# A change to a kernel

A Trainium2 kernel in raw Bass. Each change is traced through the code before it is run; then its result is given, and at the end why.

## The inputs

From the reference program:

~~~python
D_MODEL = 1024
BATCH = 1
SEQ = 512
DEPTH = 1
N_META = 16
CHUNK = 64
N_PAD = CHUNK - N_META
GLA_HEADS = 4
GLA_DK = 128
GLA_DV = 256
GLA_KEY = GLA_HEADS * GLA_DK
GLA_VAL = GLA_HEADS * GLA_DV
GATE_RANK = 16
GATE_TAU = 16.0
SSM_WIDTH = D_MODEL
SSM_GROUP = 16
SSM_GROUPS = SSM_WIDTH // SSM_GROUP
SSM_STATE = 64
D_FF = 4 * D_MODEL
EPS = 1e-6
Q_END = GLA_KEY
K_END = Q_END + GLA_KEY
V_END = K_END + GLA_VAL
R_END = V_END + GLA_VAL
A_END = R_END + GATE_RANK
U_END = A_END + SSM_WIDTH
G1_END = U_END + D_MODEL
IN_WIDTH = G1_END + D_MODEL
N_HEADS = 8
QK_NOPE_DIM = 64
QK_ROPE_DIM = 32
V_HEAD_DIM = 64
Q_LORA_RANK = 384
KV_LORA_RANK = 256
ROPE_BASE = 10000.0
Q_BLOCK = 128
QK_DIM = QK_NOPE_DIM + QK_ROPE_DIM
ATTN_WIDTH = N_HEADS * V_HEAD_DIM
CONV_CHANNELS = 512
CONV_KERNEL = 31
N_GROUPS = 4
EXPERTS_PER_GROUP = 8
TOP_K_IN_GROUP = 2
D_EXPERT = 128
IN_COLS = Q_LORA_RANK + KV_LORA_RANK + QK_ROPE_DIM + 2 * CONV_CHANNELS + 2 * D_MODEL
def setup_inputs(seed=0):
    out = dict(first_inputs(seed))
    for name, value in second_inputs(seed + 1).items():
        if name != "x":
            out[name + "_2"] = value
    return out
def setup_inputs(seed=0):
    import zlib
    import numpy as np
    out = dict(_drawn_inputs(seed))
    spreads = {}
    factors = {'a_re': 8.0,
     'b_re': 3.301,
     'b_im': 3.365,
     'c_re': 3.314,
     'c_im': 3.359,
     'b_glu': 4.515,
     'ada_b_2': 5.447,
     'norm1_g_2': 8.0,
     'norm2_g_2': 8.0,
     'q_norm_g_2': 8.0,
     'w_uq_2': 4.716,
     'kv_norm_g_2': 8.0,
     'conv_b_2': 8.0,
     'conv_ln_g_2': 8.0,
     'conv_ln_b_2': 8.0,
     'router_group_b_2': 8.0,
     'router_expert_b_2': 8.0,
     'final_norm_g_2': 2.754}
    for name, (base, spread) in spreads.items():
        noise = np.random.default_rng([zlib.crc32(name.encode()), seed]).standard_normal(out[name].shape)
        drawn = base * np.exp(spread * noise) if base else spread * noise
        out[name] = __import__('jax').numpy.asarray(drawn.astype(out[name].dtype))
    for name, factor in factors.items():
        out[name] = (out[name] * factor).astype(out[name].dtype)
    return out
~~~

## The kernel

This version passes the check below. Parts that the changes do not touch are left out, as marked.

~~~python
from contextlib import ExitStack
import math
import numpy as np
import concourse.bass as bass
from concourse import mybir
F32 = mybir.dt.float32
I32 = mybir.dt.int32
U32 = mybir.dt.uint32
F32R = mybir.dt.float32r
BF16 = mybir.dt.bfloat16
ALU = mybir.AluOpType
ACT = mybir.ActivationFunctionType
# ... lines 13 to 63 left out
ROW = 1024 + 8
# ... lines 65 to 79 left out
    def sig(self, *names):
        self.n += 1
        for name in names:
            self.table[name] = (self.sem, self.n)
        return self.sem, 1
    def own(self):
        return self.sem, self.n
    def end(self, *name):
        self.table[name] = (self.sem, self.n)
    def wait_ge(self, sem, value):
        if value > self.met.get(sem.name, 0):
            self.g.wait_ge(sem, value)
            self.met[sem.name] = value
class Banks:
    def __init__(self, banks):
        self.banks, self.place = banks, {}
# ... lines 96 to 100 left out
        before = self.tenant.get(i)
# ... lines 102 to 110 left out
    def at(self, *tile):
        return self.banks[self.place[tile]][:, :]
def program(nc, W, wmoe, mcst, vecs, cst, xT, wal, wgu, bc, rw, posr, posc, xslot, yslot, prep, bbar, ushuf, yshuf, out):
    ctx = ExitStack()
    with ctx:
        MUL, ADD, SUB, MAX = ALU.mult, ALU.add, ALU.subtract, ALU.max
        def semaphore(name):
            return ctx.enter_context(nc.semaphore(name))
        pe_done, act_done, dve_done, pool_done = [semaphore(n) for n in ("pe_done", "act_done", "dve_done", "pool_done")]
        ring_landed = [semaphore(f"ring_landed{i}") for i in range(RING)]
        slot_landed = [semaphore(f"slot_landed{i}") for i in range(RING + 3)]
        block_landed = [semaphore(f"block_landed{i}") for i in range(2)]
# ... lines 123 to 141 left out
        def at(*name):
            if not counted:
                return values.get(name, (pe_done, 0))
            return values[name]
# ... lines 146 to 149 left out
        banks = Banks([ctx.enter_context(nc.psum_tensor(f"bank{i}", [128, 512], F32)) for i in range(8)])
# ... lines 151 to 177 left out
        zt = tile("zeros", 36376, ROW)
# ... lines 179 to 184 left out
        dc, S, SC = tile("chunk_decay", 4288, 2, 9), tile("gla_state", 33808, 8, 256), tile("gla_scores", 35856, 2, 512)
# ... lines 186 to 191 left out
        own = tile("own_group", 4744, 8)
# ... lines 193 to 234 left out
        LT, L, HT = tile("logits_t", 10688, 512), tile("logits", 11200, 4, 36), tile("h_tokens", 11344, 4, ROW)
# ... lines 236 to 238 left out
        XS = tile("block", 0, 2, ROW)
# ... lines 240 to 242 left out
        YS, PD = tile("block_out", 6160, 2, 512), tile("hidden", 7184, 2, 512)
# ... lines 244 to 268 left out
        def b16(a):
            return a.unsqueeze(2).to_broadcast([128, 32, 16])
        def bc_(a, n):
            return a.unsqueeze(2).to_broadcast([128, 4, n])
# ... lines 273 to 289 left out
        def tensor(g):
# ... lines 291 to 536 left out
            def spread_scale(name):
                b = fresh(name, "scale")
                p.wait_ge(*at("inverse", name))
                for m in range(4):
                    t = mm(b[:, 128 * m:128 * m + 128], rt4[:, m:m + 1].to_broadcast([128, 128]), ident, True, True)
                t.then_inc(*p.sig((name, "scale")))
                banks.close(name, "scale")
# ... lines 544 to 732 left out
            def pick_block():
# ... lines 734 to 743 left out
                b = fresh("shares")
                p.wait_ge(*at("token_weights"))
                for m in range(4):
                    t = mm(b[:, 0:8], OH[:, m, :], HT[:, m, 1024:ROW], m == 0, m == 3)
                t.then_inc(*p.sig(("shares",)))
                banks.close("shares")
            def turn_block(n):
                for hf in range(2):
                    b = fresh("xt", n, hf)
                    p.wait_ge(block_landed[n % 2], 16 * ((n + 1) // 2))
                    for k in range(4):
                        t = g.transpose(b[:, 128 * k:128 * k + 128], XS[:, n % 2, 512 * hf + 128 * k:512 * hf + 128 * k + 128], ident)
                    t.then_inc(*p.sig(("xt", n, hf)))
                    banks.close("xt", n, hf)
            def gate_up(n, pr, kh):
# ... lines 759 to 762 left out
                b = fresh("gu", n, pr) if kh == 0 else banks.at("gu", n, pr)
# ... lines 764 to 766 left out
                t.then_inc(*p.sig(("gu", n, pr), ("part_used", c), ("xt_read", n)))
                if kh:
                    banks.close("gu", n, pr)
            def turn_hidden(n, pr):
                b = fresh("th", n, pr)
                p.wait_ge(*at("hidden", n, pr))
# ... lines 773 to 806 left out
        def scalar(g):
            a = Tally(g, act_done, values)
            def high(n):
# ... lines 810 to 812 left out
                g.activation(wst[:, side(n), 0, :], ringt[:, n % RING, :], ACT.Copy).then_inc(*a.sig(("high", n)))
# ... lines 814 to 817 left out
            def copies(name, i, per, cuts, out_of, scale=None):
                for j in range(per * i, per * i + per):
                    for c in range(cuts):
                        a.wait_ge(*at(name, j, c))
                        b, o = banks.at(name, j, c), out_of(j, c)
                        if scale is None:
                            g.activation(o, b[:, 0:o.shape[1]], ACT.Copy).then_inc(*a.sig(("free", name, j, c), (name + "_out", j, c)))
                        else:
                            g.activation(o, b[:, 0:o.shape[1]], ACT.Copy, scale=scale).then_inc(*a.sig(("free", name, j, c), (name + "_out", j, c)))
# ... lines 827 to 830 left out
            def root(name, o, dim, w):
                b = banks.at(*name)
                a.wait_ge(*at(*name))
                g.activation(o, b[:, 0:w], ACT.Sqrt, scale=1.0 / dim, bias=eps).then_inc(*a.sig(("free", *name), ("root", *name)))
# ... lines 835 to 843 left out
            for k in range(8):
                a.wait_ge(*at("xn_value", k))
                g.activation(xnh[:, k, :], HT0[:, k, :], ACT.Copy).then_inc(*a.sig(("xn_high", k)))
            a.wait_ge(wal_landed, 16)
            g.activation(walh, walt, ACT.Copy).then_inc(*a.sig(("wal_high",)))
# ... lines 849 to 854 left out
            g.activation(rho8, mag, ACT.Exp, scale=8.0).then_inc(*a.sig(("rho8",)))
# ... lines 856 to 865 left out
            def v_out(half):
                for m in range(5):
# ... lines 868 to 870 left out
                    g.activation(o, b if m < 4 else b[0:16, :], ACT.Copy).then_inc(*a.sig(("free", "v", half, m), ("v_out", half, m)))
# ... lines 872 to 877 left out
            for h in range(4):
                a.wait_ge(*at("gate_abs", h, 1))
                g.activation(e1[:, h, :], e1[:, h, :], ACT.Exp, scale=-1.0).then_inc(*a.sig(("gate_exp", h)))
# ... lines 881 to 885 left out
            def decays(h):
# ... lines 887 to 890 left out
                g.activation(QK[:, 2 * z, :], ex0, ACT.Exp, scale=sc).then_inc(*a.sig())
                g.activation(QK[:, 2 * z + 1, :], ex0, ACT.Exp, scale=-sc).then_inc(*a.sig())
                g.activation(ex2, cs[:, 16:NT], ACT.Exp, scale=sc).then_inc(*a.sig())
                a.wait_ge(*at("out_decay", h))
                g.activation(ex1, ex1, ACT.Exp, scale=sc).then_inc(*a.sig())
                g.activation(dc[:, z, 1:9], chunks(cs[:, 16:NT])[:, :, 63], ACT.Exp, scale=sc).then_inc(*a.sig(("decayed", h)))
            def u_out(i):
# ... lines 898 to 900 left out
                for j in (2 * i, 2 * i + 1):
                    for c in range(2):
                        a.wait_ge(*at("u", j, c))
                        o = U[:, j, :, 33 * c:33 * c + 33].rearrange("p s c -> p c s")
                        g.activation(o, in_chunks(banks.at("u", j, c)[:, 0:264]), ACT.Copy).then_inc(*a.sig(("free", "u", j, c), ("u_out", j, c)))
                    a.wait_ge(*a.own())
                    g.dma_start(ushuf[j].rearrange("s p c -> p s c"), U[:, j, :, :]).then_inc(u_stored, 16)
            def gate_r(i):
                for j in (2 * i, 2 * i + 1):
# ... lines 910 to 917 left out
                    g.activation(rt[2 * z + 1], b, ACT.Copy).then_inc(*a.sig(("free", "r", j, 0), ("r_out", j)))
# ... lines 919 to 931 left out
            for h in range(4):
# ... lines 933 to 936 left out
                g.activation(kst, banks.at("kst", h).rearrange("p (a m) -> p a m", a=4), ACT.Copy).then_inc(*a.sig(("free", "kst", h)))
                a.wait_ge(*at("ksm", h))
                g.activation(ksm[0:16, :], banks.at("ksm", h)[0:16, 0:128], ACT.Copy).then_inc(*a.sig(("free", "ksm", h), ("k_meta", h)))
# ... lines 940 to 954 left out
            def spread(cb):
# ... lines 956 to 960 left out
                for k in range(2):
                    for e in range(2):
                        r = slice(64 * e, 64 * e + 64)
                        x = BB[r, k, 64 * cb:64 * cb + 64].rearrange("p (q h) -> p q h", q=4)
                        g.activation(BZ2[r, :, 128 * k + e:128 * k + e + 121:8], x, ACT.Copy, scale=1.0 - 2 * k).then_inc(*a.sig(("b_spread", cb)))
            def moduli(cb):
                if cb > 1:
                    a.wait_ge(*at("scanned", cb - 2))
                g.activation(RHO[:, cb % 2, :, 1:65], rho8[:, 4 * cb:4 * cb + 4].unsqueeze(2).to_broadcast([128, 4, 64]), ACT.Copy).then_inc(
                    *a.sig(("moduli", cb)))
            def weights_turned(cb):
                for k in range(2):
                    a.wait_ge(*at("gt", cb, k))
                    g.activation(GT[:, cb % 2, k, :], banks.at("gt", cb, k), ACT.Copy).then_inc(*a.sig(("free", "gt", cb, k), ("g_turned", cb, k)))
            def toeplitz(cb):
# ... lines 976 to 979 left out
                for k in range(8):
                    g.activation(o[:, :, k], banks.at("kt", cb)[:, 0:128], ACT.Copy, scale=own[:, k:k + 1]).then_inc(
                        *a.sig(("free", "kt", cb), ("toeplitz", cb)))
            def across_out(cb):
# ... lines 984 to 986 left out
                for e in range(2):
                    a.wait_ge(*at("across", cb, e))
                    g.activation(YA[z][:, e::2, :], banks.at("across", cb, e)[:, 0:256].rearrange("p (q c) -> p q c", q=4), ACT.Copy).then_inc(
# ... lines 990 to 992 left out
            def gelu_square(cb):
                a.wait_ge(*at("y", cb))
                g.activation(YB[cb % 2], U[:, cb, :, 2:66], ACT.Square, scale=math.sqrt(0.044715)).then_inc(*a.sig(("gelu_square", cb)))
            def gelu_sigmoid(cb):
                a.wait_ge(*at("gelu_cube", cb))
                g.activation(YB[cb % 2], YB[cb % 2], ACT.Sigmoid, scale=2 * math.sqrt(2 / math.pi)).then_inc(*a.sig(("gelu_sig", cb)))
# ... lines 999 to 1025 left out
            def mixed_high(lo):
                for k in range(lo, lo + 4):
                    g.activation(in_chunks(gh[:, k, :]), by_token(k), ACT.Copy).then_inc(*a.sig(("g_high", k)))
# ... lines 1029 to 1032 left out
            for i in range(1, 4):
# ... lines 1034 to 1038 left out
                if i == 2:
                    a.wait_ge(*at("end", "ssm", "dve"))
                    a.wait_ge(*at("r_gated", 7))
                    for k in range(8):
                        g.activation(oh[:, k, :], O[:, k, :], ACT.Copy).then_inc(*a.sig(("o_high", k)))
# ... lines 1044 to 1054 left out
            for i in range(4):
                next_high("glua", i)
                next_high("glub", i)
                for j in (2 * i, 2 * i + 1):
# ... lines 1059 to 1066 left out
                    g.activation(mh[:, j, :], SZ[:, j, :], ACT.Copy).then_inc(*a.sig(("m_high", j)))
# ... lines 1068 to 1084 left out
            def root_by_token(name):
                a.wait_ge(*at(name))
                g.activation(rt4, banks.at(name)[:, 0:4], ACT.Sqrt, scale=1.0 / 1024, bias=eps).then_inc(*a.sig(("free", name), ("root", name)))
# ... lines 1088 to 1090 left out
            for i in range(4):
# ... lines 1092 to 1094 left out
                for j in (2 * i, 2 * i + 1):
# ... lines 1096 to 1098 left out
                    g.activation(Z[:, j, :], b, ACT.Copy).then_inc(*a.sig(("free", "wo", j, 0), ("wo_out", j)))
            root_by_token("mix_post")
            a.wait_ge(*at("end", "wo", "pe"))
            for k in range(8):
                a.wait_ge(*at("ffn_pre", "x", k))
                g.activation(hh[:, k, :], X[:, k, :], ACT.Identity, scale=vec("g_ffn_pre")[:, k:k + 1]).then_inc(*a.sig(("h_high", k)))
# ... lines 1105 to 1107 left out
            for hf in range(2):
# ... lines 1109 to 1117 left out
                for i in range(8):
# ... lines 1119 to 1121 left out
                    for j in (i - 1, i):
                        if hf == 0:
                            a.wait_ge(*at("f2", 0, j))
                            g.activation(Z[:, j, :], banks.at("f2", 0, j), ACT.Copy).then_inc(*a.sig(("free", "f2", 0, j), ("f2_half", j)))
# ... lines 1126 to 1141 left out
            def conv_gate(i):
                next_high("cin", i)
                for j in (2 * i, 2 * i + 1):
                    a.wait_ge(*at("cin", j, 0))
                    b = banks.at("cin", j, 0)
                    if j < 4:
                        g.activation(CA[:, j, :], b, ACT.Copy).then_inc(*a.sig(("free", "cin", j, 0), ("cin_out", j)))
# ... lines 1149 to 1162 left out
            for i in range(3):
                next_high("lat", i)
                for j in (2 * i, 2 * i + 1):
                    if j < 5:
                        a.wait_ge(*at("lat", j, 0))
                        g.activation(LAT[:, j, :], banks.at("lat", j, 0), ACT.Copy).then_inc(*a.sig(("free", "lat", j, 0), ("lat_out", j)))
# ... lines 1169 to 1178 left out
            for name, lo, n, h in (("q_ms", 0, 3, qlh), ("kv_ms", 3, 2, kvh)):
# ... lines 1180 to 1184 left out
                for k in range(n):
                    a.wait_ge(*at("lat_value", lo + k))
                    g.activation(h[:, k, :], LAT[:, lo + k, :], ACT.Copy).then_inc(*a.sig(("lat_high", lo + k)))
# ... lines 1188 to 1194 left out
            for i in range(2):
                next_high("uq", i)
                for h in range(4 * i, 4 * i + 4):
                    a.wait_ge(*at("uq", h, 0))
                    g.activation(QH[0:64, h, :], banks.at("uq", h, 0)[0:64, :], ACT.Copy).then_inc(*a.sig(("uq_out", h)))
            next_high("kv", 0)
            for h in range(8):
                a.wait_ge(*at("kh", h))
                g.activation(KH[0:64, h, :], banks.at("kh", h)[0:64, :], ACT.Copy).then_inc(*a.sig(("free", "kh", h), ("kh_ready",)))
# ... lines 1204 to 1209 left out
            for m in range(4):
                a.wait_ge(*at("v2", m))
                g.activation(V2[:, m, :], banks.at("v2", m), ACT.Copy).then_inc(*a.sig(("free", "v2", m), ("v2_ready",)))
            a.wait_ge(*at("end", "heads", "pe"))
            for h in range(8):
                for kb in range(4):
# ... lines 1216 to 1218 left out
                    g.activation(PT[kb], banks.at("pt", h, kb), ACT.Copy).then_inc(*a.sig(("free", "pt", h, kb), ("probs_t", h)))
                if h < 7:
                    soften(h + 1)
                if h % 2:
                    a.wait_ge(*at("attended", h))
                    g.activation(ath[:, h // 2, :], banks.at("pv", h // 2), ACT.Copy).then_inc(*a.sig(("at_high", h // 2)))
# ... lines 1225 to 1236 left out
            a.wait_ge(*at("end", "attention", "pe"))
            for c in range(4):
                a.wait_ge(*at("conv_silu", c))
                g.activation(cvh[:, c, :], CO[:, c, :], ACT.Copy).then_inc(*a.sig(("cv_high", c)))
            for i in range(2):
                next_high("oa", i)
            for i in range(2):
                next_high("oc", i)
                for j in range(4 * i, 4 * i + 4):
                    a.wait_ge(*at("mixed2", j))
                    g.activation(m2h[:, j, :], GA[:, j, :], ACT.Copy).then_inc(*a.sig(("m2_high", j)))
            for i in range(4):
                if i < 3:
                    next_high("wo2", i)
                if i == 3:
                    root_table()
                for j in (2 * i, 2 * i + 1):
                    a.wait_ge(*at("x2", j))
                    square_to_add("moe_pre", j, X[:, j, :])
            a.wait_ge(*at("end", "mix2", "pe"))
            def rows_out(r, hf):
                a.wait_ge(*at("rows", r, hf))
                g.activation(ROWS[:, r, 512 * hf:512 * hf + 512], banks.at("rows", r, hf), ACT.Copy).then_inc(
                    *a.sig(("free", "rows", r, hf), ("rows_out", r)))
            rows_out(0, 0)
            rows_out(0, 1)
            root_by_token("moe_pre")
            rows_out(1, 0)
            for k in range(8):
                a.wait_ge(*at("hb_value", k))
                g.activation(HB[:, k, :], HB[:, k, :], ACT.Identity, bias=ada[3][:, k:k + 1]).then_inc(*a.sig(("hb", k)))
                if k == 1:
                    rows_out(1, 1)
            def tokens(name, o, m):
                for hf in range(2):
                    a.wait_ge(*at(name, m, hf))
                    g.activation(o[:, m, 512 * hf:512 * hf + 512], banks.at(name, m, hf), ACT.Copy).then_inc(
                        *a.sig(("free", name, m, hf), (name + "_out", m)))
            a.wait_ge(*at("end", "mix2", "dve"))
            tokens("xtk", XTK, 0)
            a.wait_ge(*a.own())
            g.activation(small[:, 40:41], eps, ACT.Exp).then_inc(*a.sig())
            for m in range(4):
                tokens("ht", HT, m)
            tokens("xtk", XTK, 1)
            a.wait_ge(*at("exp_in"))
            g.activation(RO["eg"], RO["eg"], ACT.Exp).then_inc(*a.sig())
            g.activation(RO["exx"], RO["exx"], ACT.Exp).then_inc(*a.sig(("exps",)))
            tokens("xtk", XTK, 2)
            tokens("xtk", XTK, 3)
            a.end("end", "routing", "act")
            def part(c):
                y = c % NP
                a.wait_ge(slot_landed[c % NS], 16 * (c // NS + 1))
                if c >= NP:
                    a.wait_ge(*at("part_used", c - NP))
                elif c < 2:
                    a.wait_ge(*at("used", SPL[-2 + c] if len(SPL) % 2 == 0 else SPL[-1 - c]))
                    a.wait_ge(*at("used", SPL[-1]))
                else:
                    a.wait_ge(*at("end", "routing", "pe"))
                    a.wait_ge(*at("end", "routing", "dve"))
                g.activation(parts[y][:, 0, :], slots[c % NS], ACT.Copy).then_inc(*a.sig(("part_high", c)))
            def turn_block(n):
                z = n % 2
                for hf in range(2):
                    a.wait_ge(*at("xt", n, hf))
                    if n > 1:
                        a.wait_ge(*at("xt_read", n - 2))
                    g.activation(XH[z][:, 4 * hf:4 * hf + 4, :], banks.at("xt", n, hf).rearrange("p (k m) -> p k m", k=4), ACT.Copy).then_inc(
                        *a.sig(("xt_high", n, hf)))
            def turn_hidden(n, pr):
                a.wait_ge(*at("th", n, pr))
                if n or pr > 1:
                    a.wait_ge(*at("th_read", *((n, pr - 2) if pr > 1 else (n - 1, pr + 2))))
                g.activation(TH[:, pr % 2, :], banks.at("th", n, pr)[:, 0:256], ACT.Copy).then_inc(*a.sig(("th_high", n, pr)))
            def gate(n, pr):
                d = PD[:, pr % 2, :].rearrange("p (x e m) -> p x e m", x=2, e=2)
                gu = banks.at("gu", n, pr).rearrange("p (e x m) -> p e x m", e=2, x=2)
                a.wait_ge(*at("gu", n, pr))
# ... lines 1317 to 1322 stand in the diff
                    part(upto[0])
                    upto[0] += 1
            part(0)
            part(1)
            upto[0] = 2
            turn_block(0)
            for n in range(NB):
                for pr in range(4):
                    parts_for(PLACE[n, "ex", 2 * pr])
                    before = (n, pr - 1) if pr else (n - 1, 3)
                    if pr or n:
                        turn_hidden(*before)
                    parts_for(PLACE[n, "ex", 2 * pr + 1])
                    gate(n, pr)
                    if pr or n:
                        parts_for(PLACE[before[0], "dn", before[1]])
                    if pr == 2 and n < NB - 1:
                        turn_block(n + 1)
            turn_hidden(NB - 1, 3)
            for m in range(4):
                c = ss[:, m:m + 1]
                a.wait_ge(*at("y_added", m))
                g.activation(XTK[:, m, :], HT[:, m, 0:1024], ACT.Square, accum_out=c).then_inc(*a.sig())
                a.wait_ge(*a.own())
                g.activation(c, c, ACT.Sqrt, scale=1.0 / 1024, bias=eps).then_inc(*a.sig(("y_root", m)))
        def low(t, g, n):
            t.wait_ge(*at("high", n))
            hi = wst[:, side(n), 0, :].bitcast(F32)
            g.tensor_tensor(wst[:, side(n), 1, :], ringt[:, n % RING, :], hi, SUB).then_inc(*t.sig(("low", n), ("released", n)))
        def vector(g):
            v = Tally(g, dve_done, values)
            def next_low(name, i):
                k = ORDER[UNIT[name, i]] + 1
                if k < len(SPL) and SPL[k] not in POOL_LOW:
                    low(v, g, SPL[k])
            def inverse(o, *need):
                v.wait_ge(*at(*need))
                g.reciprocal(o, o).then_inc(*v.sig(("inverse", *need)))
            def scaled(k, o, x, gain, inv, name):
                v.wait_ge(*inv)
                g.scalar_tensor_tensor(out=o, in0=x, scalar=gain, in1=rs, op0=MUL, op1=MUL).then_inc(*v.sig((name, k)))
            low(v, g, 0)
            inverse(rst[:, 512:NT], "root", "ms", 1)
            inverse(rst[:, 0:512], "root", "ms", 0)
            v.wait_ge(vecs_landed, 16)
            v.wait_ge(*v.own())
            for k in range(9):
                if k < 8:
                    v.wait_ge(x_landed[k // 2], 16)
                    g.scalar_tensor_tensor(out=HT0[:, k, :], in0=HT0[:, k, :], scalar=vec("g_mix_pre")[:, k:k + 1], in1=rst,
                                           op0=MUL, op1=MUL).then_inc(*v.sig(("xn_value", k)))
                if k % 2:
                    v.wait_ge(*at("xn_high", k - 1))
                    g.tensor_tensor(xnl[:, k - 1, :], HT0[:, k - 1, :], xnh[:, k - 1, :].bitcast(F32), SUB).then_inc(*v.sig(("xn", k - 1)))
            v.wait_ge(*at("wal_high"))
            g.tensor_tensor(wall, walt, walh.bitcast(F32), SUB).then_inc(*v.sig(("wal",)))
            def alow_out():
                for h, (lo, hi) in enumerate(HALVES):
                    v.wait_ge(*at("alow", h))
                    g.tensor_copy(alow[0:16, lo:hi], banks.at("alow", h)[0:16, 0:hi - lo]).then_inc(*v.sig(("free", "alow", h), ("a_low",)))
            def reduce_angle(r, theta, n):
                g.tensor_scalar(n, theta, 1.0 / (2 * math.pi), MAGIC, MUL, ADD).then_inc(*v.sig())
                v.wait_ge(*v.own())
                g.tensor_scalar(n, n, -MAGIC, None, ADD).then_inc(*v.sig())
                v.wait_ge(*v.own())
                g.scalar_tensor_tensor(out=r, in0=n, scalar=-C1, in1=theta, op0=MUL, op1=ADD).then_inc(*v.sig())
                v.wait_ge(*v.own())
                g.scalar_tensor_tensor(out=r, in0=n, scalar=-C2, in1=r, op0=MUL, op1=ADD).then_inc(*v.sig())
                v.wait_ge(*v.own())
                g.scalar_tensor_tensor(out=r, in0=n, scalar=-C3, in1=r, op0=MUL, op1=ADD).then_inc(*v.sig())
                v.wait_ge(*v.own())
            def product(o, x, y):
                n = o.shape[1]
                t = [tE[:, k, 0:32 * n].rearrange("p (n g) -> p n g", g=32) for k in range(4)]
                v.wait_ge(*v.own())
                g.tensor_tensor(t[0], x[:, :, 0, :], y[:, :, 0, :], MUL).then_inc(*v.sig())
                g.tensor_tensor(t[1], x[:, :, 1, :], y[:, :, 1, :], MUL).then_inc(*v.sig())
                g.tensor_tensor(t[2], x[:, :, 0, :], y[:, :, 1, :], MUL).then_inc(*v.sig())
                g.tensor_tensor(t[3], x[:, :, 1, :], y[:, :, 0, :], MUL).then_inc(*v.sig())
                v.wait_ge(*v.own())
# ... lines 1403 to 1415 left out
            def phasors(x):
                product(x[:, 2:3], x[:, 1:2], x[:, 1:2])
                product(x[:, 3:5], x[:, 1:3], x[:, 2:3].to_broadcast([128, 2, 2, 32]))
                product(x[:, 5:9], x[:, 1:5], x[:, 4:5].to_broadcast([128, 4, 2, 32]))
            def turns(cb):
# ... lines 1421 to 1424 left out
                xa = [EA[:, :, k, gs].rearrange("p a q -> p q a").unsqueeze(3).to_broadcast([128, 4, 9, 8]) for k in range(2)]
                xb = [EB[:, 0:8, k, gs].rearrange("p b q -> p q b").unsqueeze(2).to_broadcast([128, 4, 9, 8]) for k in range(2)]
# ... lines 1427 to 1434 left out
            def weights_out(cb):
                z = cb % 2
                gs = slice(4 * cb, 4 * cb + 4)
                pw = [PW[:, :, k, gs].rearrange("p j g -> p g j").unsqueeze(3).to_broadcast([128, 4, 9, 16]) for k in range(2)]
                c_r, c_i = [x[:, gs, :].unsqueeze(2).to_broadcast([128, 4, 9, 16]) for x in (cr, ci)]
# ... lines 1440 to 1503 left out
            def decays(h):
# ... lines 1505 to 1516 left out
                g.tensor_tensor(chunks(ex0), cx, cx[:, :, 32:33].to_broadcast([128, 8, 64]), SUB).then_inc(*v.sig(("in_decay", h)))
                g.tensor_tensor(chunks(ex1[:, 16:NT]), cx[:, :, 63:64].to_broadcast([128, 8, 64]), cx, SUB).then_inc(*v.sig())
                g.tensor_tensor(ex1[:, 0:16], cs[:, 15:16].to_broadcast([128, 16]), cs[:, 0:16], SUB).then_inc(*v.sig(("out_decay", h)))
            def scale(h):
# ... lines 1521 to 1579 left out
            scale(0)
            next_low("u", 0)
            weights_out(5)
            for h in range(4):
# ... lines 1584 to 1616 left out
                if h < 3:
# ... lines 1618 to 1620 left out
                    scale(h + 1)
# ... lines 1622 to 1631 left out
            def weights_in(cb):
                if cb:
                    v.wait_ge(*at("gt", cb - 1, 1))
                pw = [PW[:, 7::-1, k, 4 * cb:4 * cb + 4].rearrange("p j g -> p g j").unsqueeze(3).to_broadcast([128, 4, 8, 16])
                      for k in range(2)]
                bb = [BB[:, k, 64 * cb:64 * cb + 64].rearrange("p (g h) -> p g h", h=16).unsqueeze(2).to_broadcast([128, 4, 8, 16])
# ... lines 1638 to 1645 left out
            def scan(cb):
# ... lines 1647 to 1654 left out
                g.tensor_tensor(t[2], s[0], e[:, 1], MUL).then_inc(*v.sig(("free", "sx", cb, 0)))
                v.wait_ge(*at("sx", cb, 1))
                g.tensor_tensor(t[1], s[1], e[:, 1], MUL).then_inc(*v.sig())
                g.tensor_tensor(t[3], s[1], e[:, 0], MUL).then_inc(*v.sig(("free", "sx", cb, 1)))
# ... lines 1659 to 1671 left out
                turn = [e[:, k:k + 1, :, 1:65].to_broadcast([128, 2, 4, 64]) for k in range(2)]
# ... lines 1673 to 1767 left out
            def residual(name, after, gain, then=None):
                inverse_by_token(after)
                scale = banks.at(after, "scale")
                v.wait_ge(*at(after, "scale"))
                for k in range(10):
# ... lines 1773 to 1777 left out
                    if k < 8:
                        if name == "ffn_pre":
                            v.wait_ge(*at("wo_out", k))
                        g.scalar_tensor_tensor(out=Z[:, k, :], in0=Z[:, k, :], scalar=gain[:, k:k + 1], in1=scale, op0=MUL, op1=MUL).then_inc(
                            *v.sig((name, "z", k), ("free", after, "scale")))
# ... lines 1783 to 1859 left out
            v.wait_ge(*at("attn_pre", "scale"))
            for k in range(9):
                if k < 8:
                    v.wait_ge(*at("attn_pre", "x", k))
                    g.scalar_tensor_tensor(out=mt[:, k, :], in0=X[:, k, :], scalar=g1[:, k:k + 1], in1=banks.at("attn_pre", "scale"),
                                           op0=MUL, op1=MUL).then_inc(*v.sig(("h2_value", k), ("free", "attn_pre", "scale")))
# ... lines 1866 to 2023 left out
            v.wait_ge(*at("moe_pre", "scale"))
            for k in range(8):
                g.scalar_tensor_tensor(out=HB[:, k, :], in0=X[:, k, :], scalar=g2[:, k:k + 1], in1=banks.at("moe_pre", "scale"), op0=MUL, op1=MUL).then_inc(
                    *v.sig(("hb_value", k), ("free", "moe_pre", "scale")))
            v.wait_ge(*at("logits"))
            g.tensor_copy(LT[0:36, :], banks.at("logits")[0:36, :]).then_inc(*v.sig(("free", "logits"), ("lt",)))
            rbv = vec("rb").unsqueeze(1).to_broadcast([128, 4, 36])
            v.wait_ge(*at("logits_t"))
            g.tensor_tensor(L, banks.at("logits_t")[:, 0:144].rearrange("p (m c) -> p m c", m=4), rbv, ADD).then_inc(*v.sig(("free", "logits_t")))
            def first_max(oh_, x, m, n, rev, *name):
# ... lines 2034 to 2036 left out
                g.tensor_tensor(oh_, oh_, rev.unsqueeze(1).to_broadcast([128, 4, n]), MUL).then_inc(*v.sig())
# ... lines 2038 to 2054 left out
            ng = rk[:, 7, :]
            v.wait_ge(*v.own())
            g.tensor_scalar(nb, ng, 0.0, None, ALU.is_gt).then_inc(*v.sig())
            for lim in (128.0, 256.0, 384.0):
                v.wait_ge(*v.own())
                g.scalar_tensor_tensor(out=nb, in0=ng, scalar=lim, in1=nb, op0=ALU.is_gt, op1=ADD).then_inc(*v.sig())
            g.memset(s4[:, 0:1], 0.0).then_inc(*v.sig())
            for q in range(3):
                v.wait_ge(*v.own())
                g.tensor_tensor(s4[:, q + 1:q + 2], s4[:, q:q + 1], nb[:, q:q + 1], ADD).then_inc(*v.sig())
            blk, off, mult = MCT[:, 152:152 + NB], MCT[:, 128:140], MCT[:, 140:152]
            v.wait_ge(route_landed, 32)
            v.wait_ge(*v.own())
            g.tensor_scalar(bgr, blk, s4[:, 1:2], None, ALU.is_ge).then_inc(*v.sig())
            for q in (2, 3):
                v.wait_ge(*v.own())
                g.scalar_tensor_tensor(out=bgr, in0=blk, scalar=s4[:, q:q + 1], in1=bgr, op0=ALU.is_ge, op1=ADD).then_inc(*v.sig())
            v.wait_ge(*v.own())
            g.tensor_tensor(ixf, bgr.unsqueeze(2).to_broadcast([128, NB, 12]), mult.unsqueeze(1).to_broadcast([128, NB, 12]), MUL).then_inc(*v.sig())
            v.wait_ge(*v.own())
            g.tensor_tensor(ixf, ixf, off.unsqueeze(1).to_broadcast([128, NB, 12]), ADD).then_inc(*v.sig())
            v.wait_ge(*v.own())
            g.tensor_copy(IX[:, 4:4 + NB * 12], ixf.rearrange("p b u -> p (b u)")).then_inc(*v.sig(("weight_rows",)))
            g.tensor_scalar(RO["s128"], s4, 128.0, None, MUL).then_inc(*v.sig())
            v.wait_ge(*v.own())
            g.tensor_tensor(rk[:, 0:4, :], rk[:, 0:4, :], RO["s128"].unsqueeze(1).to_broadcast([128, 4, 4]), ADD).then_inc(*v.sig())
            v.wait_ge(*v.own())
            g.tensor_tensor(rk[:, 0:4, :], rk[:, 0:4, :], og_, MUL).then_inc(*v.sig())
            v.wait_ge(*v.own())
            g.tensor_reduce(RO["sl"], rk[:, 0:4, :], AX, ADD).then_inc(*v.sig())
            v.wait_ge(*v.own())
            g.tensor_copy(IX[:, 0:4], RO["sl"]).then_inc(*v.sig(("token_rows",)))
            v.wait_ge(iota_landed, 16)
            for m in range(4):
                g.tensor_scalar(OH[:, m, :], iota, RO["sl"][:, m:m + 1], None, ALU.is_equal).then_inc(*v.sig(("slot_hot",)))
            g.tensor_tensor(RO["tmp4"], LE, og_.unsqueeze(2).to_broadcast([128, 4, 8, 4]), MUL).then_inc(*v.sig())
            v.wait_ge(*v.own())
            g.tensor_reduce(es, RO["tmp4"], AX, ADD).then_inc(*v.sig())
            v.wait_ge(*v.own())
            g.tensor_reduce(RO["m1"], es, AX, MAX).then_inc(*v.sig())
            v.wait_ge(*v.own())
            g.tensor_tensor(exx, es, bc_(RO["m1"], 8), SUB).then_inc(*v.sig(("exp_in",)))
            first_max(o1, es, RO["m1"], 8, con("rev8"))
            v.wait_ge(*v.own())
            g.scalar_tensor_tensor(out=es2, in0=o1, scalar=BIG, in1=es, op0=MUL, op1=ADD).then_inc(*v.sig())
            v.wait_ge(*v.own())
            g.tensor_reduce(RO["m2"], es2, AX, MAX).then_inc(*v.sig())
            first_max(o2, es2, RO["m2"], 8, con("rev8"))
            v.wait_ge(*v.own())
            g.tensor_tensor(o1, o1, o2, ADD).then_inc(*v.sig())
            v.wait_ge(*v.own())
            v.wait_ge(*at("exps"))
            g.tensor_tensor(wn, exx, o1, MUL).then_inc(*v.sig())
            g.tensor_reduce(RO["sg"], eg, AX, ADD).then_inc(*v.sig())
            v.wait_ge(*v.own())
            g.reciprocal(RO["gv"], RO["sg"]).then_inc(*v.sig())
            g.tensor_reduce(RO["sw"], wn, AX, ADD).then_inc(*v.sig())
            v.wait_ge(*v.own())
            g.reciprocal(RO["sw"], RO["sw"]).then_inc(*v.sig())
            v.wait_ge(*v.own())
            g.tensor_tensor(RO["sw"], RO["sw"], RO["gv"], MUL).then_inc(*v.sig())
            v.wait_ge(*v.own())
            g.tensor_tensor(wn, wn, bc_(RO["sw"], 8), MUL).then_inc(*v.sig())
            v.wait_ge(*v.own())
            g.tensor_copy(HT[:, :, 1024:ROW], wn).then_inc(*v.sig(("token_weights",)))
            v.end("end", "routing", "dve")
            def part(c):
                y = c % NP
                v.wait_ge(*at("part_high", c))
                g.tensor_tensor(parts[y][:, 1, :], slots[c % NS], parts[y][:, 0, :].bitcast(F32), SUB).then_inc(*v.sig(("part", c)))
            def turn_block(n):
                z = n % 2
                for hf in range(2):
                    v.wait_ge(*at("xt_high", n, hf))
                    k = slice(4 * hf, 4 * hf + 4)
                    b = banks.at("xt", n, hf).rearrange("p (k m) -> p k m", k=4)
                    g.tensor_tensor(XL[z][:, k, :], b, XH[z][:, k, :].bitcast(F32), SUB).then_inc(*v.sig(("free", "xt", n, hf), ("xt_split", n, hf)))
            def turn_hidden(n, pr):
                z = pr % 2
                v.wait_ge(*at("th_high", n, pr))
# ... lines 2135 to 2150 stand in the diff
                    v.wait_ge(*at("rows_out", 0))
                    if n:
                        v.wait_ge(y_stored, 16 * n)
                    g.tensor_tensor(YS[:, hf, :], banks.at("y", n, hf), ROWS[:, 0, 512 * hf:512 * hf + 512], MUL).then_inc(
                        *v.sig(("free", "y", n, hf), ("y_out", n)))
            upto = [0]
            def parts_for(c):
                while upto[0] < min(c + NP, NG):
                    part(upto[0])
                    upto[0] += 1
            part(0)
            turn_block(0)
# ... lines 2163 to 2169 stand in the diff
                    parts_for(PLACE[n, "ex", 2 * pr])
                    before = (n, pr - 1) if pr else (n - 1, 3)
                    if pr or n:
                        turn_hidden(*before)
                    parts_for(PLACE[n, "ex", 2 * pr + 1])
                    hidden(n, pr)
                    if pr or n:
                        parts_for(PLACE[before[0], "dn", before[1]])
                        if before[1] == 3:
                            block_out(before[0])
                    if pr == 2 and n < NB - 1:
                        turn_block(n + 1)
            turn_hidden(NB - 1, 3)
            block_out(NB - 1)
            v.wait_ge(*at("rows_out", 1))
            def finish(m):
                y = HT[:, m, 0:1024]
                v.wait_ge(*at("y_root", m))
                g.reciprocal(ss[:, 4 + m:5 + m], ss[:, m:m + 1]).then_inc(*v.sig())
                v.wait_ge(*v.own())
                g.scalar_tensor_tensor(out=y, in0=y, scalar=ss[:, 4 + m:5 + m], in1=ROWS[:, 1, :], op0=MUL, op1=MUL).then_inc(*v.sig(("out", "rows", m)))
            for m in range(4):
                v.wait_ge(back_landed[m], 16)
                v.wait_ge(*at("xtk_out", 3))
                g.tensor_tensor(HT[:, m, 0:1024], HT[:, m, 0:1024], XTK[:, m, :], ADD).then_inc(*v.sig(("y_added", m)))
                if m:
                    finish(m - 1)
            finish(3)
        def gpsimd(g):
            q = Tally(g, pool_done, values)
            def next_low(name, i):
                k = ORDER[UNIT[name, i]] + 1
                if k < len(SPL) and SPL[k] in POOL_LOW:
                    q.wait_ge(*q.own())
                    low(q, g, SPL[k])
            def gate_r(i):
                for j in (2 * i, 2 * i + 1):
                    z = j % 2
                    q.wait_ge(*at("r_out", j))
                    q.wait_ge(*at("head", j // 2, j % 2))
                    q.wait_ge(*q.own())
                    g.tensor_tensor(rt[2 * z], rt[2 * z], rt[2 * z + 1], MUL).then_inc(*q.sig())
                    q.wait_ge(*q.own())
                    g.tensor_tensor(O[:, j, :], O[:, j, :], rt[2 * z], MUL).then_inc(*q.sig(("r_gated", j)))
            for k in (1, 3, 5, 7):
                q.wait_ge(*at("xn_high", k))
                q.wait_ge(*q.own())
                g.tensor_tensor(xnl[:, k, :], HT0[:, k, :], xnh[:, k, :].bitcast(F32), SUB).then_inc(*q.sig(("xn", k)))
            q.wait_ge(*q.own())
            g.memset(zt, 0.0).then_inc(*q.sig(("zeros",)))
            q.wait_ge(slots_cleared, 16 * NB)
            def store_turns(cb):
                q.wait_ge(*at("turns", cb))
                g.dma_start(prep[cb][:, 1152:PREP], TU[cb % 2].rearrange("p k x -> p (k x)")).then_inc(turn_stored[cb % 2], 16)
            def store_weights(cb):
                q.wait_ge(*at("weights_out", cb))
                g.dma_start(prep[cb][:, 0:1152], WO[cb % 2].rearrange("p k x -> p (k x)")).then_inc(weights_stored[cb % 2], 16)
            for cb in range(4):
                store_turns(cb)
            for cb in range(3):
                store_weights(cb)
            for cb in range(4, 8):
                store_turns(cb)
            for z in range(2):
                q.wait_ge(turn_stored[z], 64)
            g.memset(SC, 0.0).then_inc(*q.sig(("scores_zero",)))
            store_weights(3)
            store_weights(4)
            q.wait_ge(*at("parameters"))
            g.dma_start(bbar, BC[:, 0:2, :].rearrange("p k x -> p (k x)")).then_inc(bbar_stored, 16)
            for cb in range(5, 8):
                store_weights(cb)
            gate_r(0)
            q.wait_ge(*at("end", "gla", "pe"))
            q.wait_ge(*at("end", "gla", "act"))
            q.wait_ge(*at("end", "gla", "dve"))
            q.wait_ge(*q.own())
            g.memset(RHO[:, :, :, 0:1], 0.0).then_inc(*q.sig())
            g.memset(BZ2, 0.0).then_inc(*q.sig(("spread_zero",)))
            gate_r(1)
# ... lines 2250 to 2276 left out
            g.tensor_copy(KH[64:96, :, :], kpe[64:96, :].unsqueeze(1).to_broadcast([32, 8, 512])).then_inc(*q.sig(("kpe_ready",)))
# ... lines 2278 to 2310 left out
        def sync(g):
# ... lines 2312 to 2383 left out
            def load_block(n):
                if n > 1:
                    s.wait_ge(*at("hidden", n - 2, 3))
                g.dma_start(XS[:, n % 2, :], xslot[128 * n:128 * n + 128, :]).then_inc(block_landed[n % 2], 16)
# ... lines 2388 to 2401 left out
        for engine in (tensor, scalar, vector, gpsimd, sync):
# ... lines 2403 to 2435 left out
    own = p[:, None] % 8 == np.arange(8)[None, :]
# ... lines 2437 to 2492 left out
def kernel(**inputs):
# ... lines 2494 to 2499 left out
    args["xslot"] = nc.dram_tensor("xslot", (128 * NB, ROW), F32, kind="Internal").ap()
# ... lines 2501 to 2509 left out
~~~

## The check

Each version is built for the chip and then run in the instruction-level simulator with its race detector on. The run must end, and the outputs must be finite and agree with the reference within bounds. A version can fail by a data race, a semaphore race, a deadlock, NaN or inf, wrong values, a read of memory that it has not written, or a refusal by the build. The simulator fills memory that was never written with NaN and refuses most reads of bytes that still belong to an earlier tile.

## Change 1, to the kernel above

~~~diff
--- before.py
+++ after.py
@@ -1317,6 +1317,13 @@
                 if n or pr > 1:
                     a.wait_ge(*at("th", *((n, pr - 2) if pr > 1 else (n - 1, pr + 2))))
                 g.activation(d[:, 0], gu[:, :, 0, :], ACT.Sigmoid).then_inc(*a.sig(("gate_sig", n, pr)))
+                if n:
+                    a.wait_ge(block_landed[n % 2], 16 * ((n + 1) // 2))
+                else:
+                    a.wait_ge(*at("shares_in"))
+                for e in range(2):
+                    c = XS[:, n % 2, 1024 + 2 * pr + e:1025 + 2 * pr + e]
+                    g.activation(d[:, 1, e, :], gu[:, e, 1, :], ACT.Copy, scale=c).then_inc(*a.sig(("share_up", n, pr)))
             upto = [0]
             def parts_for(c):
                 while upto[0] < min(c + NP, NG):
@@ -2135,16 +2142,12 @@
                 g.tensor_tensor(TL[:, z, :], banks.at("th", n, pr)[:, 0:256], TH[:, z, :].bitcast(F32), SUB).then_inc(
                     *v.sig(("free", "th", n, pr), ("th_split", n, pr)))
             def hidden(n, pr):
-                z = n % 2
                 d = PD[:, pr % 2, :].rearrange("p (x e m) -> p x e m", x=2, e=2)
                 gu = banks.at("gu", n, pr).rearrange("p (e x m) -> p e x m", e=2, x=2)
-                c = XS[:, z, 1024 + 2 * pr:1026 + 2 * pr].unsqueeze(2).to_broadcast([128, 2, 128])
-                v.wait_ge(*at("gate_sig", n, pr))
+                v.wait_ge(*at("share_up", n, pr))
                 g.tensor_tensor(d[:, 0], d[:, 0], gu[:, :, 0, :], MUL).then_inc(*v.sig())
                 v.wait_ge(*v.own())
-                g.tensor_tensor(d[:, 0], d[:, 0], gu[:, :, 1, :], MUL).then_inc(*v.sig(("free", "gu", n, pr)))
-                v.wait_ge(*v.own())
-                g.tensor_tensor(d[:, 0], d[:, 0], c, MUL).then_inc(*v.sig(("hidden", n, pr)))
+                g.tensor_tensor(d[:, 0], d[:, 0], d[:, 1], MUL).then_inc(*v.sig(("free", "gu", n, pr), ("hidden", n, pr)))
             def block_out(n):
                 for hf in range(2):
                     v.wait_ge(*at("y", n, hf))
@@ -2163,7 +2166,7 @@
             part(1)
             upto[0] = 2
             v.wait_ge(*at("shares"))
-            g.tensor_copy(XS[:, 0, 1024:ROW], banks.at("shares")[:, 0:8]).then_inc(*v.sig(("free", "shares")))
+            g.tensor_copy(XS[:, 0, 1024:ROW], banks.at("shares")[:, 0:8]).then_inc(*v.sig(("free", "shares"), ("shares_in",)))
             v.wait_ge(*v.own())
             for n in range(NB):
                 for pr in range(4):
~~~

### Trace

1. The diff, hunk by hunk.
- Hunk 1, scalar `gate(n, pr)`: adds a wait on `block_landed[n % 2]` for n > 0 or on `shares_in` for n = 0. Adds two Copy activations that read PSUM `gu[:, e, 1, :]`, take `XS[:, n % 2, 1024 + 2*pr + e]` as scale, write `d[:, 1, e, :]` in `PD`, and signal `share_up` on `act_done`.
- Hunk 2, vector `hidden(n, pr)`: the wait moves from `gate_sig` to `share_up`. Three multiplies become two. The last reads `d[:, 1]` and carries both `("free", "gu", n, pr)` and `("hidden", n, pr)`. The vector read of `XS` is gone.
- Hunk 3, vector: the copy of bank `shares` into `XS[:, 0, 1024:ROW]` also signals `shares_in` on `dve_done`.

2. Shapes and columns. `PD[:, z, :]` holds 512 columns, split as x=2, e=2, m=128. `d[:, 0]` is columns 0..255 and `d[:, 1, e, :]` is columns 256+128e..383+128e. The bank is split e, x, m, so `gu[:, e, 1, :]` is columns 128..255 for e=0 and 384..511 for e=1. Both sides are [128, 128].
The scale column is 1024 for pr=0, e=0, 1028 for pr=2, e=0, and 1031 for pr=3, e=1. `ROW` is 1032, so the slice `1031:1032` is inside the row. The old slice `1024 + 2*pr:1026 + 2*pr` paired the same column with the same e.

3. Operand legality. The Trainium skill, "ScalarE: Activation LUTs", states that scale may be a [128,1] per-partition pointer operand, and `c` has that shape in SBUF. ScalarE may read PSUM. The last vector multiply has two SBUF inputs from one tile, both starting at partition 0, so they share a quadrant. No memory, bank or semaphore is added.

4. Values. Old: ((sigmoid(g)·g)·u)·c. New: (sigmoid(g)·g)·(u·c). Only the rounding order differs, in fp32.

5. Who writes the scale columns for n = 0? The vector copy from bank `shares` writes `XS[:, 0, 1024:ROW]`, and it now carries `shares_in`. `gate(0, pr)` waits on that value before each read, which orders the read after the write.
Can this wait close a cycle? Before the copy the vector engine runs `part(0)`, `turn_block(0)`, `part(1)`. These need `part_high` 0 and 1 and `xt_high` (0, hf), which scalar issues in `part(0)`, `part(1)`, `turn_block(0)` before its loop. The copy also needs `shares`, which needs `token_weights` from the vector routing, earlier still. Nothing there depends on `gate(0, 0)`.
Scalar runs `parts_for` before `gate(0, 0)`, waiting on `part_used` and slot loads. Those waits are unchanged and stand above the new one.

6. Is `16 * ((n + 1) // 2)` on `block_landed[n % 2]` the right count for n > 0? The values are: n=1, semaphore 1, 16; n=2, semaphore 0, 16; n=3, semaphore 1, 32; n=4, semaphore 0, 32.
Semaphore 0 at 16 for block 2 would be wrong if block 0 also arrived by `load_block`. The tensor `turn_block` waits `16 * ((n + 1) // 2)`, which is 0 for n=0, and `pick_block` with the `shares` copy builds block 0 on chip. So block 2 is the first load on semaphore 0, and 16 is its full count. The calls of `load_block` are left out.
Could a later load help to meet the wait? The next increment of `block_landed[n % 2]` comes from `load_block(n + 2)`, which waits `("hidden", n, 3)`. That follows `share_up` (n, 3), which follows every scalar wait for block n. Each wait value is met by one DMA only, and the later DMA is now ordered behind the new waits. The `met` table drops the repeats for pr = 1..3.

7. Can `load_block(n + 2)` overwrite `XS[:, n % 2, :]` under the scalar reads? The chain is `share_up` (n, 3), then the vector wait, the first multiply, `v.wait_ge(*v.own())`, the second multiply, `hidden` (n, 3), and the sync wait.
`sig` overwrites the table entry, so `share_up` (n, pr) names the e=1 activation. Every scalar instruction shown increments `act_done` by one on completion, so that value is reached only when all earlier ones are counted, e=0 and pr = 0..2 included. For block 0, the copy of hunk 3 precedes `hidden(0, 3)` in the same count, so load 2 is also behind it.

8. The new region `d[:, 1]`: who writes before the read? Scalar writes both halves in `gate(n, pr)`, and vector reads them after `share_up` (n, pr). All 256 columns are written on every trip.
Can the write of trip (n, pr) overtake the vector read from two trips earlier in the same `pr % 2` slot? `gate` waits `("th", n, pr - 2)` or `("th", n - 1, pr + 2)`. The tensor `turn_hidden` signals `th` after `p.wait_ge(*at("hidden", n, pr))`, and `hidden` rides on the multiply that reads `d[:, 1]`. For (0, 2) the wait is `th` (0, 0); for (1, 0) it is `th` (0, 2); for (NB-1, 3) it is `th` (NB-1, 1). Each matches the slot.

9. First trips (0, 0) and (0, 1): do these bytes still serve an earlier tile? `PD` starts at 7184 and spans 2·512 words, to 8208. The new writes cover 7440..7696 and 7952..8208, inside the declared tile, and `YS` ends at 6160 + 1024 = 7184, below it. The printed old code touched only `d[:, 0]`, so these words are newly used.
`parts_for` runs `part(c)` with c ≥ 2 before the first gate when NP > 2, waiting for `end routing` of tensor and vector. `shares_in` also puts the write behind all vector routing work and behind the `shares` matmul. The layout lines 236 to 268 are mostly left out, so a live overlap with another tile can be neither shown nor excluded.

10. PSUM bank `gu` (n, pr). Scalar reads it three times, all after `a.wait_ge(*at("gu", n, pr))`. Vector reads it once, after `share_up`. The Trainium skill, "PSUM — Partial Sum Buffer", warns that a ScalarE read and a VectorE read of one bank collide even on disjoint columns. Had the vector wait stayed on `gate_sig`, the Copy reads would overlap the vector read. The wait on `share_up` separates them.
The `free` signal is on the second multiply, after the own-wait covering the first, so the tensor engine reuses the bank after all four reads.

11. Neighbours and removed waits. The Sigmoid writes `d[:, 0]` and the Copies write disjoint columns; none reads another's output, so no scalar own-wait is needed. Copy is in every table set. The removed `gate_sig` wait is implied by `share_up`, a higher `act_done` value. The removed own-wait guarded the removed multiply. The first multiply's write of `d[:, 0]` is still ordered before the second by the remaining `v.wait_ge(*v.own())`.
`share_up` and `shares_in` are looked up through `at`, which returns a default until counted; the two-pass driver is left out.

12. Weighing. No printed line gives a race, a cycle, an illegal operand or a changed value. The riskiest new access is the scalar read of `XS` scale columns against the DMA loads: it is closed in front by the `block_landed` and `shares_in` waits, and behind by `s.wait_ge(*at("hidden", n - 2, 3))` through `share_up`. The remaining doubt is the unseen layout under `d[:, 1]`. The version is expected to pass.

Verdict before the run: it passes the check (chance of passing: 88 in 100).

### Result

The version passed the check. It also gave the right result on a Trainium2 chip.

## Why change 1 passed

A near version failed with a data race:

~~~text
PsumBankConflict: PSUM bank conflict (core 0): DVE READ(bank0) and the earlier Activation READ(bank0) both use PSUM bank 0, partitions 0-31, and nothing orders them: the earlier instruction is Activation instruction #760 and engine DVE is only synchronized with Activation instructions through #758.
Prior Instruction I-9523 : ACT Activation out=[dt.float32@hidden_186_set+384:[[1024, 128], [1, 128]]] in=[dt.float32@bank0_set+384:[[512, 128], [1, 128]], 0, dt.float32@block_178_set+1025:[[2064, 128], [1, 1]], 0] func=ActivationFunctionType.Copy  update:S[act_done]++1
[cut]
~~~

From that version to this one:

~~~diff
--- before.py
+++ after.py
@@ -2145,8 +2145,7 @@
                 d = PD[:, pr % 2, :].rearrange("p (x e m) -> p x e m", x=2, e=2)
                 gu = banks.at("gu", n, pr).rearrange("p (e x m) -> p e x m", e=2, x=2)
-                v.wait_ge(*at("gate_sig", n, pr))
+                v.wait_ge(*at("share_up", n, pr))
                 g.tensor_tensor(d[:, 0], d[:, 0], gu[:, :, 0, :], MUL).then_inc(*v.sig())
                 v.wait_ge(*v.own())
-                v.wait_ge(*at("share_up", n, pr))
                 g.tensor_tensor(d[:, 0], d[:, 0], d[:, 1], MUL).then_inc(*v.sig(("free", "gu", n, pr), ("hidden", n, pr)))
             def block_out(n):
~~~

The most exposed place is the PSUM bank of `("gu", n, pr)`. The change adds two ScalarE Copy reads of `gu[:, e, 1, :]` after the Sigmoid, while VectorE still reads `gu[:, :, 0, :]` from that bank. The Trainium skill, "PSUM — Partial Sum Buffer", states the rule: two engines on one bank and quadrant collide, read against read included, even on disjoint columns. The message applies the same rule.

`v.wait_ge(*at("share_up", n, pr))` at the head of `hidden` keeps the engines apart. `sig` overwrites the table entry, so the value names the e=1 Copy, the last scalar read of the bank.

The near version waited on `gate_sig` there and on `share_up` only before the second multiply. That orders the read of `d[:, 1]` but not the first multiply's PSUM read. The message matches: DVE is synchronized through #758, likely the Sigmoid, while #760 is the Copy from `bank0_set+384` into `hidden_186_set+384` with scale `block_178_set+1025`, which is e=1, pr=0, slot 0. The DVE instruction is cut; it is likely `g.tensor_tensor(d[:, 0], d[:, 0], gu[:, :, 0, :], MUL)`. Before the change `gate_sig` was enough, because the Sigmoid was the one scalar read of the bank in `gate`. The near version on a chip: not run.

The trace in hindsight. Step 10 decided it: it named the read-against-read bank collision that a wait left on `gate_sig` would allow, which is the near version's message, and closed it with `share_up`. No step's conclusion is found false. One remark in step 7 is too wide: not every scalar instruction shown increments `act_done`, since the `g.dma_start(ushuf[j]` in `u_out` increments `u_stored`; the activations in `gate` all do, so the ordering argued there stands.

Step 6 rested on left-out calls of `load_block` and inferred that block 0 is built on chip; step 9 rested on left-out layout lines; step 11 on the left-out two-pass driver. The run settles these for the check: the race detector found no unordered access to the `XS` scale columns or to words 7440..7696 and 7952..8208, and the lookups of `share_up` and `shares_in` resolved without deadlock. The chip run separately gave the right result.

To carry over. When a read of a PSUM bank is added on ScalarE ahead of VectorE's reads of that bank, check that the wait in front of VectorE's first PSUM read covers ScalarE's last read of the bank. A wait placed only before the instruction that consumes ScalarE's output leaves an earlier VectorE read of the bank unguarded, even on disjoint columns.
